# A change to a kernel

A Trainium2 kernel in raw Bass for eight cores. Each change is traced through the code before it is run; then its result is given, and at the end why.

## The inputs

From the reference program:

~~~python
D_MODEL = 1024
BATCH = 1
SEQ = 1024
DEPTH = 1
CHUNK = 64
HEAD_DIM = 64
D_MIX = D_MODEL
ROPE_THETA = 10000.0
NORM_EPS = 1e-6
SUBLN_EPS = 1e-5
NEG_INF = -1e30
SWA_WIDTH = D_MIX // 2
SWA_HEADS = SWA_WIDTH // HEAD_DIM
SWA_KV_HEADS = 2
SWA_GROUP = SWA_HEADS // SWA_KV_HEADS
SWA_WINDOW = 128
SWA_WINDOW_CHUNKS = SWA_WINDOW // CHUNK
DIFF_WIDTH = D_MIX - SWA_WIDTH
DIFF_HEADS = DIFF_WIDTH // (2 * HEAD_DIM)
Q_BLOCK = 128
Q_A = SWA_HEADS * HEAD_DIM
K_A = SWA_KV_HEADS * HEAD_DIM
V_A = SWA_KV_HEADS * HEAD_DIM
G_A = SWA_WIDTH
Q_B = DIFF_HEADS * 2 * HEAD_DIM
K_B = DIFF_HEADS * 2 * HEAD_DIM
V_B = DIFF_HEADS * 2 * HEAD_DIM
G_B = DIFF_WIDTH
IN_COLS = [Q_A, K_A, V_A, G_A, Q_B, K_B, V_B, G_B]
SPLITS = [int(v) for v in np.cumsum(IN_COLS)[:-1]]
D_IN = int(sum(IN_COLS))
kernel_name = "hymba_swa_sink_diffattn_gated_trunk"
_drawn_inputs = setup_inputs
def setup_inputs(seed: int = 0) -> dict:
    key = jax.random.key(seed)
    ks = jax.random.split(key, 12)
    f32 = jnp.float32
    x = jax.random.normal(ks[0], (BATCH, SEQ, D_MODEL), f32)
    norm_w = 1.0 + 0.02 * jax.random.normal(ks[1], (DEPTH, D_MODEL), f32)
    w_in = jax.random.normal(ks[2], (DEPTH, D_MODEL, D_IN), f32) * D_MODEL ** -0.5
    sinks = 0.5 * jax.random.normal(ks[3], (DEPTH, SWA_HEADS), f32)
    lambda_q1 = 0.1 * jax.random.normal(ks[4], (DEPTH, HEAD_DIM), f32)
    lambda_k1 = 0.1 * jax.random.normal(ks[5], (DEPTH, HEAD_DIM), f32)
    lambda_q2 = 0.1 * jax.random.normal(ks[6], (DEPTH, HEAD_DIM), f32)
    lambda_k2 = 0.1 * jax.random.normal(ks[7], (DEPTH, HEAD_DIM), f32)
    subln_w = 1.0 + 0.02 * jax.random.normal(ks[8], (DEPTH, 2 * HEAD_DIM), f32)
    w_o = jax.random.normal(ks[9], (DEPTH, D_MIX, D_MODEL), f32) * D_MIX ** -0.5
    final_norm_w = 1.0 + 0.02 * jax.random.normal(ks[10], (D_MODEL,), f32)
    return {"x": x, "norm_w": norm_w, "w_in": w_in, "sinks": sinks,
            "lambda_q1": lambda_q1, "lambda_k1": lambda_k1,
            "lambda_q2": lambda_q2, "lambda_k2": lambda_k2,
            "subln_w": subln_w, "w_o": w_o, "final_norm_w": final_norm_w}
def setup_inputs(seed=0):
    import zlib
    import numpy as np
    out = dict(_drawn_inputs(seed))
    spreads = {}
    factors = {'norm_w': 3.843,
     'sinks': 64.0,
     'lambda_k1': 5.688,
     'lambda_q2': 6.038,
     'subln_w': 25.096,
     'final_norm_w': 8.493}
    for name, (base, spread) in spreads.items():
        noise = np.random.default_rng([zlib.crc32(name.encode()), seed]).standard_normal(out[name].shape)
        drawn = base * np.exp(spread * noise) if base else spread * noise
        out[name] = __import__('jax').numpy.asarray(drawn.astype(out[name].dtype))
    for name, factor in factors.items():
        out[name] = (out[name] * factor).astype(out[name].dtype)
    return out
~~~

## The kernel

This version passes the check below. Parts that the changes do not touch are left out, as marked.

~~~python
from contextlib import ExitStack
import numpy as np
from concourse import mybir
F32 = mybir.dt.float32
F32R = mybir.dt.float32r
ALU = mybir.AluOpType
ACT = mybir.ActivationFunctionType
AX_X = mybir.AxisListType.X
NCORES = 8
P = 128
S = 1024
D = 1024
HD = 64
CHUNK = 64
KD = D // P
NS = S // P
HALF = 512
NB = 4
NG = 4
NKV = 2
NCHUNK = S // CHUNK
SCALE = HD ** -0.5
LAMBDA_INIT = 0.8 - 0.6
NORM_EPS = 1e-6
SUBLN_EPS = 1e-5
NEG = -1e30
FREQS = HD // 2
QA, KA, VA, GA, QB, KB, VB, GB = 0, 512, 640, 768, 1280, 1792, 2304, 2816
A, B = 0, 1
OWN = NS
N_ROWS = NS + 1
NEAR = (3, 7)
KEYS_OF = (S // 2, S)
ROPES = [("kb", t) for t in range(NS)] + [("qb", 0), ("qa", 0), ("ka", 0), ("ka", 1)]
ROPE_NO = {r: n for n, r in enumerate(ROPES)}
def make_plan():
    plan = []
    def splits(*kinds):
        plan.extend(("split", piece) for piece in kinds)
    plan += [("warm",)]
    splits(("kb", 0), ("x", 0), ("kb", 1), ("x", 1), ("kb", 2), ("x", 2), ("kb", 3), ("x", 3))
    plan += [("first", p) for p in range(KD // 2)] + [("square", 0)]
    splits(("x", 4), ("x", 5), ("x", 6), ("x", 7))
    plan += [("square", 1), ("rope", ROPES[0]), ("square", 2), ("sum", ROPES[0]), ("rope", ROPES[1]), ("square", 3),
             ("sum", ROPES[1])]
    plan += [("keys", 4, 0, KD), ("turn", ROPES[0])]
    coming = {0: ("qb", 0), 1: ("qb", 1), 2: ("qb", 2), 3: ("qb", 3), 4: ("qa", 0)}
    for n in range(5):
        t, half = 5 + n // 2, (n % 2) * KD // 2
        plan += [("rope", ROPES[n + 2]), ("turned", ROPES[n])]
        if n < 4:
            plan += [("square", n + 4)]
        plan += [("sum", ROPES[n + 2]), ("split", coming[n])]
        if n == 3:
            plan += [("half",), ("zero",)]
        plan += [("keys", t, half, half + KD // 2), ("turn", ROPES[n + 1])]
    splits(("qa", 1))
    plan += [("turned", ROPES[5]), ("lambda",), ("keys", 7, KD // 2, KD), ("turn", ROPES[6])]
    plan += [("rope", ROPES[7]), ("turned", ROPES[6]), ("own", "qb", 0, 3), ("sum", ROPES[7]), ("turn", ROPES[7])]
    splits(("qa", 2), ("qa", 3))
    plan += [("own", "qb", 3, 4), ("turned", ROPES[7]), ("rope", ROPES[8]), ("sum", ROPES[8])]
    splits(("ga", 0))
    plan += [("own", "qa", 0, 3), ("turn", ROPES[8])]
    splits(("ga", 1))
    plan += [("own", "qa", 3, 4), ("own", "ga", 0, 2), ("turned", ROPES[8])]
    splits(("ga", 2), ("ga", 3), ("kva", 0), ("kva", 1))
    plan += [("scores", 0), ("max", 0), ("rope", ("qa", 0)), ("exp", 0), ("own", "ga", 2, 4), ("norm", 0),
             ("gate", "ga"), ("scores", 1), ("max", 1), ("sum", ("qa", 0)), ("window", 0),
             ("weights", 0)]
    splits(("gb", 0))
    plan += [("exp", 1), ("weighed", 0), ("parted", 0), ("norm", 1), ("window", 1)]
    splits(("gb", 1), ("gb", 2), ("gb", 3))
    plan += [("weights", 1), ("weighed", 1)]
    splits(("h", 0))
    plan += [("scores", 2), ("wzero",), ("rope", ("ka", 0)), ("rope", ("ka", 1)), ("parted", 1), ("max", 2), ("exp", 2), ("scores", 3),
             ("max", 3), ("norm", 2), ("turn", ("qa", 0)), ("own", "gb", 0, 3), ("turned", ("qa", 0)), ("sum", ("ka", 0)),
             ("sum", ("ka", 1)), ("exp", 3), ("norm", 3)]
    splits(("h", 1))
    plan += [("weights", 2), ("turn", ("ka", 0)), ("turn", ("ka", 1)), ("weights", 3), ("weighed", 2), ("turned", ("ka", 0)),
             ("turned", ("ka", 1)), ("parted", 2), ("own", "gb", 3, 4), ("weighed", 3), ("parted", 3), ("gate", "gb"), ("wscores",),
             ("wsoftmax",)]
    splits(("vb", 0), ("h", 2))
    plan += [("wexp", 0)]
    coming = {0: [("h", 3)], 1: [("vb", 1), ("h", 4)], 2: [("h", 5), ("vb", 2)], 3: [("h", 6), ("h", 7)],
              4: [("vb", 3), ("wo", 6)], 5: [("wo", 7), ("wo", 0)], 6: [("wo", 1), ("wo", 2), ("wo", 3), ("wo", 4)], 7: [("wo", 5)]}
    windows = {0: [("wexp", 1), ("wnorm",)], 1: [("wparts",)], 2: [("wturn",)], 3: [("wvalues",)], 4: [("gateturn",), ("wmix",)]}
    for dt in range(KD):
        plan += [("gather", dt)]
        if dt >= 1:
            plan += [("values", dt - 1)]
        plan += [("gathered", dt)]
        plan += windows.get(dt, [])
        splits(*coming[dt])
    plan += [("out", 0, 0, 3), ("values", KD - 1), ("headsum", 0), ("headsum", 1), ("gated",), ("subnorm", 0), ("subnorm", 1),
             ("out", 1, 0, 3), ("out", 2, 0, 3), ("mixturn", 0), ("out", 3, 0, 3), ("mixturn", 1)]
    plan += [("out", k, c, c + 1) for c in range(3) for k in range(NG, KD)] + [("result",)]
    return plan
PLAN = make_plan()
PIECES = [("rows", st[1]) if st[0] == "square" else st[1] for st in PLAN if st[0] in ("split", "square")]
NP_ = len(PIECES)
NUMBER = {piece: n for n, piece in enumerate(PIECES)}
RAW_SLOTS = 5
EARLY_SLOTS = 8
EARLY_PIECES = PIECES[:4]
EARLY = [(("kb", 0), 0, HALF), (("x", 0), 0, HALF // 2), (("x", 0), HALF // 2, HALF), (("kb", 0), HALF, D), (("x", 0), HALF, D)]
EARLY += [(piece, half * HALF, (half + 1) * HALF) for half in range(2) for piece in EARLY_PIECES[2:]]
BEHIND = len(EARLY_PIECES) + EARLY_SLOTS
def raw_slot(n):
    return (n - BEHIND - 1) % RAW_SLOTS
def raw_before(n):
    earlier = [m for m in (*range(len(EARLY_PIECES)), *range(BEHIND, n)) if (m if m < BEHIND else raw_slot(m)) == raw_slot(n)]
    return PIECES[earlier[-1]] if earlier else None
def early_count(piece, column):
    return next(n for n, (p, first, last) in enumerate(EARLY) if p == piece and first <= column < last) + 1
WARM = 9
PARTED_BY_DVE = (2, 3)
OUT_SHARES = ((0, HALF, 1), (HALF, 3 * HALF // 2, 4), (3 * HALF // 2, D, 2))
STORES = ((0, 5 * D // 8), (5 * D // 8, D))
RINGED = ("qb", "qa", "ga", "kva", "gb", "h", "vb", "wo")
SCALED = ("x", "vb")
IN_NEAR = [("wo", KD - 2), ("wo", KD - 1)]
RING = [piece for piece in PIECES if piece[0] in RINGED and piece not in IN_NEAR]
RING_NO = {piece: n for n, piece in enumerate(RING)}
FIRST_SLOTS, ALL_SLOTS = 6, 7
POOL_LO = []
def ring_slot(n):
    return n % ALL_SLOTS
def ring_before(n):
    earlier = [m for m in range(n) if ring_slot(m) == ring_slot(n)]
    return earlier[-1] if earlier else None
def build(nc, pieces, norm_w, cos_t, sin_t, mask_t, wmask_t, sinks, lam_t, subln_w, final_w, x_own, out):
    with ExitStack() as ctx:
        def keep(name, shape, dt=F32, stack=ctx):
            return stack.enter_context(nc.sbuf_tensor(name, shape, dt))
        raw = keep("raw", [P, RAW_SLOTS, D])
        ring_a = keep("ring_a", [P, FIRST_SLOTS, 2, D], F32R)
        rope_raw = keep("rope_raw", [P, 2, HALF])
        rope_cos = keep("rope_cos", [P, 2, HALF])
        rope_sin = keep("rope_sin", [P, 2, HALF])
        cos = keep("cos", [P, N_ROWS, FREQS])
        sin = keep("sin", [P, N_ROWS, 2, FREQS])
# ... lines 142 to 173 left out
        with ExitStack() as early:
            x_pairs = keep("x_pairs", [P, NS // 2, 2, KD, 2 * P], F32R, early)
            wkb = keep("wkb", [P, 2, KD, HALF], F32R, early)
            with ExitStack() as first:
                raw_early = keep("raw_early", [P, EARLY_SLOTS, D], F32, first)
            kT = keep("kT", [P, 2, NB, S], F32R, early)
        with ExitStack() as middle:
# ... lines 181 to 199 left out
            mixT = keep("mixT", [P, 2, KD, P], F32R, middle)
        with ExitStack() as late:
            keep("at_still", [P, 8, D], F32, late)
            x_mine = keep("x_mine", [P, D], F32, late)
            fin_w = keep("fin_w", [P, D], F32, late)
            ahT = keep("ahT", [P, 2, 2, HALF], F32R, late)
            keep("to_qbd", [P, 6, D], F32, late)
            y = keep("y", [P, D], F32, late)
            mixB = keep("mixB", [P, NB, P], F32, late)
        wprobT = qabd[:].rearrange("p m w j s -> p m w (j s)")
        ps = ctx.enter_context(nc.psum_tensor("ps", [P, 8, HALF], F32))
        def sem(name):
            return ctx.enter_context(nc.semaphore(name))
        early_in = [sem(f"early_in{n}") for n in range(len(EARLY))]
        early_hi = sem("early_hi")
        early_lo = sem("early_lo")
        raw_in = [sem(f"raw_in{b}") for b in range(RAW_SLOTS)]
        raw_early_in = [sem(f"raw_early_in{b}") for b in range(EARLY_SLOTS)]
        norm_in = sem("norm_in")
        table_in = sem("table_in")
        const_in = sem("const_in")
        late_in = sem("late_in")
        const_ok = sem("const_ok")
        hi_ok = sem("hi_ok")
        lo_dve = sem("lo_dve")
        lo_pool = sem("lo_pool")
        square_ok = sem("square_ok")
        rstd_ok = sem("rstd_ok")
        half_ok = sem("half_ok")
        proj_ok = sem("proj_ok")
        ring_used = sem("ring_used")
        evac_ok = sem("evac_ok")
        rope_cos_ok = sem("rope_cos_ok")
        rope_sin_ok = sem("rope_sin_ok")
        rope_ok = sem("rope_ok")
# ... lines 235 to 295 left out
        SPLIT = [p for p in PIECES if p[0] != "rows"]
        plan_splits = [st[1] for st in PLAN if st[0] == "split" and st[1] not in EARLY_PIECES]
        plan_squares = [st[1] for st in PLAN if st[0] == "square"]
        dve_pieces = [p for p in plan_splits if p not in POOL_LO]
        pool_pieces = [p for p in plan_splits if p in POOL_LO]
        assert sorted(plan_splits) == sorted(p for p in SPLIT if p not in EARLY_PIECES)
        assert sorted(plan_squares) == list(range(NS))
        turns = [st[1] for st in PLAN if st[0] == "turn"]
        ropes = [st[1] for st in PLAN if st[0] == "rope"]
        assert ropes == ROPES
        def hi_count(piece):
            return plan_splits.index(piece) + 1
        def wait_split(eng, piece):
            if piece in EARLY_PIECES:
                eng.wait_ge(early_lo, early_count(piece, D - 1))
            elif piece in POOL_LO:
                eng.wait_ge(lo_pool, pool_pieces.index(piece) + 1)
            else:
                eng.wait_ge(lo_dve, dve_pieces.index(piece) + 1)
        def rows_count(t):
            return plan_squares.index(t) + 1
        part_used = []
        for st in PLAN:
            if st[0] == "own":
                part_used += [(st[1], p) for p in range(st[2], min(st[3], 3))]
            if st == ("window", 1):
                part_used.append(("kva", 0))
            if st[0] == "out" and st[1] < NG and st[3] == len(OUT_SHARES):
                part_used.append(("wo", st[1]))
        def released(piece):
            kind, p = piece
            if piece in part_used:
                return ring_used, part_used.index(piece) + 1
            if kind == "h":
                return gather_ok, p + 1
            if kind == "vb":
                return values_ok, 2 * p + 2
            return proj_ok, proj_count(("ka", 1) if kind == "kva" else (kind, 0))
        def ring_of(piece):
            slot = ring_slot(RING_NO[piece])
            return ring_a[:, slot] if slot < FIRST_SLOTS else ring_b[:, slot - FIRST_SLOTS]
        def parts_of(piece):
            kind, p = piece
            if kind == "kb":
                return [wkb[:, part, 2 * p:2 * p + 2, :].rearrange("p k c -> p (k c)") for part in range(2)]
            if kind == "x":
                side, first = slice(p // 4 * P, (p // 4 + 1) * P), 2 * (p % 4)
                return [x_pairs[:, :, part, first:first + 2, side].rearrange("p t k c -> p k t c") for part in range(2)]
            if piece in IN_NEAR:
                first = 4 * IN_NEAR.index(piece)
                return [x_pairs[:, NS // 2 - 1, part, first:first + 4, :].rearrange("p k c -> p (k c)") for part in range(2)]
            return [ring_of(piece)[:, part, :] for part in range(2)]
        def raw_of(piece):
            n = NUMBER[piece]
            return raw_early[:, n - len(EARLY_PIECES), :] if n < BEHIND else raw[:, raw_slot(n), :]
        def columns(piece, source, first, last):
            hi, lo = parts_of(piece)
            if piece[0] != "x":
                return source[:, first:last], hi[:, first:last], lo[:, first:last]
            block, tiles = first // HALF, slice(first % HALF // P, (last - 1) % HALF // P + 1)
            return (source[:, first:last].rearrange("p (t c) -> p t c", c=P), hi[:, block, tiles], lo[:, block, tiles])
        def scaled_runs(piece):
            blocks = ((b * HALF, (b + 1) * HALF) for b in range(2))
            return [(columns(piece, raw_of(piece), first, last), 2 * (piece[1] % 4) + first // HALF) for first, last in blocks]
        def own_rows(part, k):
            return x_pairs[:, NS // 2 - 1, part, k, CHUNK:CHUNK + P]
        KEY_BANK = (0, 1, 2, 3, 5, 7, 0, 1)
        TURN_BANK = {("qb", 0): 5, ("qa", 0): 7, ("ka", 0): 1, ("ka", 1): 1}
        TURN_BANK.update({("kb", t): (6, 4)[t % 2] for t in range(NS)})
        OWN_BANK = {"qb": 2, "qa": 7, "ga": 6, "gb": 6}
        WINDOW_BANK = 7
        GATHER_BANK = (2, 6)
        WSCORE_BANK = (0, 3)
        WTURN_BANK = (1, 4)
        WVALUES_BANK = (7, 5)
        GATE_BANK, O_BANK, MIX_BANK = 4, (0, 3), (5, 7)
        projections = [("kb", t) for t in range(NS // 2)]
        for st in PLAN:
            if st[0] == "keys" and st[3] == KD:
                projections.append(("kb", st[1]))
            if st[0] == "own" and st[3] == 4:
# ... lines 377 to 379 left out
        def proj_count(which):
            return projections.index(which) + 1
        def score_banks(h):
            return ps[:, 3 * (h % 2):3 * (h % 2) + 2, :].rearrange("p b c -> p (b c)"), ps[:, 3 * (h % 2) + 2, :]
        def turn_places(which):
            bank = ps[:, TURN_BANK[which], :]
            if which[0] == "kb":
                frames = slice(which[1] * P, (which[1] + 1) * P)
                yield kT[:, 0, :, frames], kT[:, 1, :, frames], bank.rearrange("p (h s) -> p h s", h=NB)
            elif which[0] == "ka":
                w = which[1]
                yield kaT[:, 0, w, :], kaT[:, 1, w, :], bank[:, w * P:(w + 1) * P]
            else:
                for m in range(2):
                    rows, cols = slice(m * HD, (m + 1) * HD), slice(m * CHUNK, (m + 1) * CHUNK)
                    for level in range(2):
                        src = bank.rearrange("p (h l s) -> p h l s", h=4, l=2)[rows, :, level, :]
                        if which[0] == "qb":
                            yield qbd[rows, 0, :, level, cols], qbd[rows, 1, :, level, cols], src
                        else:
                            yield qabd[rows, 0, level, :, cols], qabd[rows, 1, level, :, cols], src
        def turn_count(which):
            return turns.index(("ka", 1) if which[0] == "ka" else which) + 1
        def pair_out(g):
            return ps[:, O_BANK[g], :].rearrange("p (h m e) -> p h m e", h=2, m=2)
        def wscore(w):
            banks = ps[:, WSCORE_BANK[w]:WSCORE_BANK[w] + 2, :]
            return banks.rearrange("p b (j m s) -> p (b j) m s", j=2, m=2)
        def mix_pair(g):
            return ps[:, MIX_BANK[g], 0:2 * P].rearrange("p (h s) -> p h s", h=2)
        def turned_rest(waits, eng, h):
            for i, (level, first) in enumerate(((B, 0), (A, NS))):
                n = KEYS_OF[level] // P
                waits.wait_ge(at_hi, 2 * h + i + 1)
                eng.tensor_tensor(at[:, 1, 0:n, h, level, :], at_raw[:, first:first + n, :],
                                  at[:, 0, 0:n, h, level, :].bitcast(F32), ALU.subtract).then_inc(at_lo, 1)
        TERMS = ((0, 0), (0, 1), (1, 0))
        block = ctx.enter_context(nc.Block())
        @block.sync
        def _(sp):
            def load(n):
                if n < BEHIND:
                    e = n - len(EARLY_PIECES)
                    sp.dma_start(raw_early[:, e, :], pieces[n]).then_inc(raw_early_in[e], 16)
                    return
                before = raw_before(n)
                if before is not None:
                    if before[0] == "rows":
                        sp.wait_ge(square_ok, rows_count(before[1]))
                    else:
                        wait_split(sp, before)
                sp.dma_start(raw[:, raw_slot(n), :], pieces[n]).then_inc(raw_in[raw_slot(n)], 16)
            for n, (piece, first, last) in enumerate(EARLY):
                cols = slice(first, last)
                sp.dma_start(raw[:, NUMBER[piece], cols], pieces[NUMBER[piece], :, cols]).then_inc(early_in[n], 16)
            for n in range(len(EARLY_PIECES), BEHIND + 1):
                load(n)
            for dst, src in ((cos[:], cos_t), (sin[:], sin_t)):
                sp.dma_start(dst, src).then_inc(table_in, 16)
            for n in range(BEHIND + 1, BEHIND + 4):
                load(n)
            for dst, src in ((lam_in, lam_t.broadcast_to([P, 4, HD])), (sink[:], sinks), (sub_w[:], subln_w.broadcast_to([P, P])),
                             (mask[:], mask_t.broadcast_to([P, 2, HALF // CHUNK])), (wmask[:], wmask_t.broadcast_to([P, 2, 2]))):
                sp.dma_start(dst, src).then_inc(const_in, 16)
            for n in range(BEHIND + 4, NP_):
                load(n)
            sp.wait_ge(weights_ok, NB)
            sp.dma_start(x_mine[:], x_own).then_inc(late_in, 16)
            sp.dma_start(fin_w[:], final_w.broadcast_to([P, D])).then_inc(late_in, 16)
            for n, (first, last) in enumerate(STORES[:-1]):
                sp.wait_ge(res_ok, n + 1)
                sp.dma_start(out[:, first:last], yw[:, first:last]).then_inc(stored, 16)
            sp.wait_ge(stored, 16 * len(STORES))
        @block.tensor
        def _(pe):
            def own(kind, p0, p1):
                for p in range(p0, p1):
                    wait_split(pe, (kind, p))
                    hi_lo = parts_of((kind, p))
                    for k in (2 * p, 2 * p + 1):
                        for n, (a, b) in enumerate(TERMS):
                            w = hi_lo[b][:, (k % 2) * HALF:(k % 2 + 1) * HALF]
                            mm = pe.matmul(ps[:, OWN_BANK[kind], :], own_rows(a, k), w,
                                           start=(k == 0 and n == 0), stop=(k == KD - 1 and n == 2))
                    mm.then_inc(proj_ok if p == 3 else ring_used, 1)
            def keys(t, k):
                for n, (a, b) in enumerate(TERMS):
                    mm = pe.matmul(ps[:, KEY_BANK[t], :], x_pairs[:, t % 4, a, k, t // 4 * P:(t // 4 + 1) * P], wkb[:, b, k, :],
                                   start=(k == 0 and n == 0), stop=(k == KD - 1 and n == 2))
                return mm
            pe.wait_ge(const_ok, 1)
            for st in PLAN:
# ... lines 472 to 474 left out
                if st[0] == "first":
                    p = st[1]
                    for k in (2 * p, 2 * p + 1):
                        for t in range(4):
                            if ("x", p) in EARLY_PIECES:
                                first = (k % 2) * HALF
                                pe.wait_ge(early_lo, max(early_count(("kb", p), first), early_count(("x", p), first + t * P)))
                            elif t == 0 and k % 2 == 0:
                                wait_split(pe, ("kb", p))
                                wait_split(pe, ("x", p))
                            mm = keys(t, k)
                            if k == KD - 1:
                                mm.then_inc(proj_ok, 1)
                if st[0] == "keys":
                    t = st[1]
                    if t == 6:
# ... lines 491 to 493 left out
                    for k in range(st[2], st[3]):
                        if t == 4 and k % 2 == 0:
                            wait_split(pe, ("x", 4 + k // 2))
                        mm = keys(t, k)
                        if k == KD - 1:
                            mm.then_inc(proj_ok, 1)
                if st[0] == "own":
                    if st[2] == 0:
# ... lines 502 to 505 left out
                        if st[1] == "ga":
                            pe.wait_ge(turn_lo, turns.index(("kb", 6)) + 1)
                            pe.wait_ge(turn_hi, turns.index(("kb", 6)) + 1)
                        if st[1] == "gb":
                            pe.wait_ge(silu_ok, 1)
                    own(*st[1:])
                if st[0] == "window":
# ... lines 513 to 525 left out
                    mm.then_inc(proj_ok, 1)
                if st[0] == "turn":
                    which = st[1]
                    n = turns.index(which)
                    pe.wait_ge(rope_ok, ROPE_NO[which] + 1)
                    bank = TURN_BANK[which]
# ... lines 532 to 546 left out
                    else:
                        src = q_a[:] if which[0] == "qa" else rope_cos[:, ROPE_NO[which] % 2, :]
                        for h in range(4):
                            tr = pe.transpose(ps[:, bank, h * P:(h + 1) * P], src[:, h * P:(h + 1) * P], ident[:])
                    tr.then_inc(turn_ok, 1)
                if st[0] == "scores":
                    h = st[1]
                    if h == 0:
                        pe.wait_ge(turn_hi, turns.index(("qb", 0)) + 1)
                        pe.wait_ge(turn_lo, turns.index(("qb", 0)) + 1)
                        pe.wait_ge(evac_ok, ROPE_NO["qb", 0] + 1)
                    if h >= 2:
# ... lines 559 to 575 left out
                if st[0] == "wscores":
                    pe.wait_ge(turn_hi, len(turns))
                    pe.wait_ge(turn_lo, len(turns))
                    for w in range(2):
                        pe.wait_ge(at_raw_ok, 2 * (NB - 1 + w))
# ... lines 581 to 650 left out
                if st[0] == "out":
# ... lines 652 to 660 left out
                    for first, last, bank in OUT_SHARES[st[2]:st[3]]:
# ... lines 662 to 664 left out
                        if k == KD - 1:
                            mm.then_inc(out_ok, 1)
                    if k < NG and st[3] == len(OUT_SHARES):
                        mm.then_inc(ring_used, 1)
        @block.scalar
        def _(act):
            chain = [0]
            def link(ins):
                chain[0] += 1
                ins.then_inc(act_chain, 1)
                act.wait_ge(act_chain, chain[0])
            def copy(out_, in_, scale=1.0):
                return nc.scalar.activation(out_, in_, ACT.Copy, scale=scale)
            def wait_raw(piece):
                n = NUMBER[piece]
                if n < BEHIND:
                    act.wait_ge(raw_early_in[n - len(EARLY_PIECES)], 16)
                else:
                    act.wait_ge(raw_in[raw_slot(n)], 16 * sum(raw_slot(m) == raw_slot(n) for m in range(BEHIND, n + 1)))
                return raw_of(piece)
            for st in PLAN:
                if st[0] == "warm":
                    act.dma_start(nw[:], norm_w).then_inc(norm_in, 16)
                    act.wait_ge(const_ok, 1)
                    copy(lam_s[:, 5:6], ident[:, 0:1])
                if st == ("split", EARLY_PIECES[0]):
                    act.wait_ge(norm_in, 16)
                    for n, (piece, first, last) in enumerate(EARLY):
                        act.wait_ge(early_in[n], 16)
                        src, hi, _ = columns(piece, raw[:, NUMBER[piece], :], first, last)
                        k = 2 * piece[1] + first // HALF
                        copy(hi, src, nw[:, k:k + 1] if piece[0] in SCALED else 1.0).then_inc(early_hi, 1)
                if st[0] == "split" and st[1] not in EARLY_PIECES:
                    piece = st[1]
                    src = wait_raw(piece)
                    if piece in IN_NEAR:
                        act.wait_ge(proj_ok, len(projections))
                    elif piece[0] in RINGED:
                        n = RING_NO[piece]
                        before = ring_before(n)
                        if before is not None:
                            act.wait_ge(*released(RING[before]))
                        if ring_slot(n) >= FIRST_SLOTS:
# ... lines 708 to 711 left out
                    else:
                        ins = copy(parts_of(piece)[0], src)
                    ins.then_inc(hi_ok, 1)
                if st[0] == "square":
                    t = st[1]
                    src = wait_raw(("rows", t))
                    nc.scalar.activation(src, src, ACT.Square, accum_out=ss[:, t:t + 1]).then_inc(square_ok, 1)
                if st[0] == "rope":
                    which = st[1]
                    r = ROPE_NO[which]
                    t = which[1] if which[0] == "kb" else OWN if which[0] in ("qb", "qa") else NEAR[which[1]]
                    if t == OWN:
                        act.wait_ge(half_ok, 1)
                    else:
                        act.wait_ge(rstd_ok, rows_count(t))
                    if r == 0:
                        act.wait_ge(proj_ok, NS // 2)
                    act.wait_ge(proj_ok, proj_count(("ka", 1) if which[0] == "ka" else which))
                    if r >= 2:
                        act.wait_ge(rope_ok, r - 1)
                    if which[0] == "ka":
                        w = which[1]
                        bank = ps[:, WINDOW_BANK, w * 2 * P:(w + 1) * 2 * P]
                        copy(v_a[:, w, :], bank[:, P:2 * P], rstd[:, t:t + 1])
                        copy(rope_raw[:, r % 2, 0:P], bank[:, 0:P], rstd[:, t:t + 1]).then_inc(evac_ok, 1)
                    else:
                        bank = KEY_BANK[which[1]] if which[0] == "kb" else OWN_BANK[which[0]]
                        copy(rope_raw[:, r % 2, :], ps[:, bank, :], rstd[:, t:t + 1]).then_inc(evac_ok, 1)
                if st[0] == "turned":
                    which = st[1]
                    act.wait_ge(turn_ok, turn_count(which))
                    if which == ("qb", 0):
                        act.wait_ge(zero_ok, 1)
                    if which == ("qa", 0):
                        act.wait_ge(wzero_ok, 1)
                    for hi, _, src in turn_places(which):
                        ins = copy(hi, src)
                    ins.then_inc(turn_hi, 1)
                if st[0] == "lambda":
                    act.wait_ge(lam_dot, 2)
                    nc.scalar.activation(lam_s[:, 2:4], lam_s[:, 0:2], ACT.Exp).then_inc(lam_exp, 1)
                if st[0] == "gate":
                    act.wait_ge(half_ok, 1)
                    act.wait_ge(proj_ok, proj_count((st[1], 0)))
                    dst = gate_a if st[1] == "ga" else gate_b
                    nc.scalar.activation(dst[:], ps[:, OWN_BANK[st[1]], :], ACT.Tanh, scale=half_rstd[:, 0:1]).then_inc(tanh_ok, 1)
                if st[0] == "exp":
                    h = st[1]
                    b = h % 2
                    act.wait_ge(max_ok, h + 1)
                    if h >= 2:
                        act.wait_ge(weights_ok, h - 1)
                    sb, sa = score_banks(h)
                    for level, src, first, bias in ((B, sb, 0, 2), (A, sa, S, 3)):
                        ins = nc.scalar.activation(prob[:, b, first:first + KEYS_OF[level]], src, ACT.Exp, scale=SCALE,
                                                   bias=mx[:, b, bias:bias + 1], accum_out=rsum[:, b, level:level + 1])
# ... lines 768 to 837 left out
        def _(dve):
            chain = [0]
            def link(ins):
                chain[0] += 1
                ins.then_inc(dve_chain, 1)
                dve.wait_ge(dve_chain, chain[0])
# ... lines 844 to 846 left out
            for st in PLAN:
                if st == ("split", EARLY_PIECES[0]):
                    for n, (piece, first, last) in enumerate(EARLY):
                        dve.wait_ge(early_hi, n + 1)
                        k = 2 * piece[1] + first // HALF
                        src, hi, lo = columns(piece, raw[:, NUMBER[piece], :], first, last)
                        if piece[0] in SCALED:
                            ins = nc.vector.scalar_tensor_tensor(out=lo, in0=src, scalar=nw[:, k:k + 1], in1=hi.bitcast(F32),
# ... lines 855 to 857 left out
                        ins.then_inc(early_lo, 1)
                if st[0] == "split" and st[1] not in POOL_LO and st[1] not in EARLY_PIECES:
                    piece = st[1]
                    src = raw_of(piece)
                    dve.wait_ge(hi_ok, hi_count(piece))
                    hi, lo = parts_of(piece)
                    if piece[0] in SCALED:
                        for (run, run_hi, run_lo), k in scaled_runs(piece):
                            ins = nc.vector.scalar_tensor_tensor(out=run_lo, in0=run, scalar=nw[:, k:k + 1],
                                                                 in1=run_hi.bitcast(F32), op0=ALU.mult, op1=ALU.subtract)
                    else:
                        ins = nc.vector.tensor_tensor(lo, src, hi.bitcast(F32), ALU.subtract)
                    ins.then_inc(lo_dve, 1)
                if st[0] == "rope":
                    which = st[1]
                    r = ROPE_NO[which]
                    t = which[1] if which[0] == "kb" else OWN if which[0] in ("qb", "qa") else NEAR[which[1]]
                    width = P if which[0] == "ka" else HALF
                    pairs = 2 * width // HD
                    if r == 0:
                        dve.wait_ge(table_in, 32)
                    dve.wait_ge(evac_ok, r + 1)
                    if r >= 2 and ROPES[r - 2][0] in ("qb", "kb"):
                        dve.wait_ge(turn_ok, turns.index(ROPES[r - 2]) + 1)
                    if r >= 2:
                        dve.wait_ge(rope_ok, r - 1)
                    table = cos[:, t, :].unsqueeze(1).broadcast_to([P, pairs, FREQS])
                    by_cos = rope_cos[:, r % 2, 0:width]
                    nc.vector.tensor_tensor(by_cos.rearrange("p (g f) -> p g f", f=FREQS),
                                            rope_raw[:, r % 2, 0:width].rearrange("p (g f) -> p g f", f=FREQS), table,
                                            ALU.mult).then_inc(rope_cos_ok, 1)
                    src = rope_raw[:, r % 2, 0:width].rearrange("p (h m f) -> p h m f", m=2, f=FREQS)
                    dst = rope_sin[:, r % 2, 0:width].rearrange("p (h m f) -> p h m f", m=2, f=FREQS)
                    nc.vector.tensor_tensor(dst, src[:, :, ::-1, :], sin[:, t].unsqueeze(1).broadcast_to([P, width // HD, 2, FREQS]),
                                            ALU.mult).then_inc(rope_sin_ok, 1)
                if st[0] == "sum":
                    which = st[1]
                    r = ROPE_NO[which]
                    width = P if which[0] == "ka" else HALF
                    by_cos = rope_cos[:, r % 2, 0:width]
                    dve.wait_ge(rope_cos_ok, r + 1)
                    dve.wait_ge(rope_sin_ok, r + 1)
                    dst = by_cos if which[0] in ("qb", "kb") else q_a[:] if which[0] == "qa" else k_a[:, which[1], :]
                    nc.vector.tensor_tensor(dst, by_cos, rope_sin[:, r % 2, 0:width], ALU.add).then_inc(rope_ok, 1)
                if st[0] == "turned":
                    which = st[1]
                    dve.wait_ge(turn_hi, turn_count(which))
                    for hi, lo, src in turn_places(which):
                        ins = nc.vector.tensor_tensor(lo, src, hi.bitcast(F32), ALU.subtract)
                    ins.then_inc(turn_lo, 1)
                if st[0] == "lambda":
                    dve.wait_ge(const_in, 16 * 5)
                    for j in range(2):
                        nc.vector.tensor_tensor_reduce(out=lam_junk[:, j], in0=lam_in[:, 2 * j], in1=lam_in[:, 2 * j + 1], scale=1.0,
                                                       scalar=0.0, op0=ALU.mult, op1=ALU.add,
                                                       accum_out=lam_s[:, j:j + 1]).then_inc(lam_dot, 1)
                    nc.vector.tensor_scalar(neg_sink[:], sink[:], -1.0, None, ALU.mult)
                    link(nc.vector.memset(lam_side[0:HD], 1.0))
                    dve.wait_ge(lam_exp, 1)
                    link(nc.vector.tensor_tensor(lam_s[:, 4:5], lam_s[:, 2:3], lam_s[:, 3:4], ALU.subtract))
                    nc.vector.tensor_scalar(lam_side[HD:P], lam_s[HD:P, 4:5], -1.0, -LAMBDA_INIT, ALU.mult,
                                            ALU.add).then_inc(lam_ok, 1)
                if st[0] == "half":
                    dve.wait_ge(rstd_ok, rows_count(NEAR[B]))
                    for side, t in enumerate(NEAR):
                        rows, theirs = (slice(n * CHUNK, (n + 1) * CHUNK) for n in (side, 1 - side))
                        ins = nc.vector.tensor_copy(rstd[rows, OWN:OWN + 1], rstd[theirs, t:t + 1])
                    link(ins)
                    nc.vector.tensor_scalar(half_rstd[:], rstd[:, OWN:OWN + 1], 0.5, None, ALU.mult).then_inc(half_ok, 1)
                if st[0] == "gate":
                    g = ("ga", "gb").index(st[1])
                    dst = (gate_a, gate_b)[g]
                    dve.wait_ge(tanh_ok, g + 1)
                    nc.vector.scalar_tensor_tensor(out=dst[:], in0=dst[:], scalar=1.0, in1=ps[:, OWN_BANK[st[1]], :],
                                                   op0=ALU.add, op1=ALU.mult).then_inc(silu_ok, 1)
                if st[0] == "max":
# ... lines 934 to 961 left out
                if st[0] == "weighed":
# ... lines 963 to 969 left out
                    for src, first, n in ((sb, 0, NS), (sa, NS, NS // 2)):
                        nc.vector.tensor_tensor(at_raw[:, first:first + n, :], src[:, 0:n * HD].rearrange("p (t s) -> p t s", s=HD),
                                                rstd[:, 0:n].unsqueeze(2).broadcast_to([P, n, HD]), ALU.mult).then_inc(at_raw_ok, 1)
                if st[0] == "parted" and st[1] in PARTED_BY_DVE:
                    h = st[1]
                    turned_rest(dve, nc.vector, h)
# ... lines 976 to 1061 left out
        def _(pool):
            chain = [0]
            def link(ins):
                chain[0] += 1
                ins.then_inc(pool_chain, 1)
                pool.wait_ge(pool_chain, chain[0])
            def inverse_root(root, mean, sums, scale, eps, done):
                link(nc.gpsimd.tensor_scalar(mean, sums, scale, eps, ALU.mult, ALU.add))
                nc.gpsimd.tensor_tensor(root, mean, minus_half[:, 0:root.shape[1]], ALU.pow).then_inc(done, 1)
# ... lines 1071 to 1074 left out
            for st in PLAN:
                if st[0] == "split" and st[1] in POOL_LO:
                    piece = st[1]
                    pool.wait_ge(hi_ok, hi_count(piece))
                    hi, lo = parts_of(piece)
                    nc.gpsimd.tensor_tensor(lo, raw_of(piece), hi.bitcast(F32), ALU.subtract).then_inc(lo_pool, 1)
                if st[0] == "square":
                    t = st[1]
# ... lines 1083 to 1087 left out
                if st[0] == "gate":
                    g = ("ga", "gb").index(st[1])
                    pool.wait_ge(silu_ok, g + 1)
                    if g == 0:
                        nc.gpsimd.tensor_scalar(gate_a[:], gate_a[:], half_rstd[:, 0:1], None, ALU.mult).then_inc(gate_ok, 1)
                    else:
                        link(nc.gpsimd.tensor_scalar(gate_b[:], gate_b[:], half_rstd[:, 0:1], 1.0 - LAMBDA_INIT, ALU.mult, ALU.mult))
                        rows = gate_b[:].rearrange("p (h e) -> p h e", h=NB)
                        nc.gpsimd.tensor_tensor(rows, rows, sub_w[:].unsqueeze(1).broadcast_to([P, NB, P]),
                                                ALU.mult).then_inc(gate_ok, 1)
                if st[0] == "parted" and st[1] not in PARTED_BY_DVE:
                    h = st[1]
                    turned_rest(pool, nc.gpsimd, h)
# ... lines 1101 to 1119 left out
def rotary_tables():
    inv_freq = (1.0 / (np.float32(10000.0) ** (np.arange(0, HD, 2, dtype=np.float32) / np.float32(HD)))).astype(np.float32)
    freqs = np.arange(S, dtype=np.float32)[:, None] * inv_freq[None, :]
    c, s = (f(freqs.astype(np.float64)).astype(np.float32) for f in (np.cos, np.sin))
    return c, np.stack([-s, s], axis=1)
def chunk_rows(*chunks):
    return np.concatenate([np.arange(c * CHUNK, (c + 1) * CHUNK) for c in chunks])
def own_rows_of(core):
    return chunk_rows(core, NCHUNK - 1 - core)
def key_chunks(core):
    a, b = core, NCHUNK - 1 - core
    before_a = a - 1 if a > 0 else a + 1
    first = [c for c in range(NCHUNK // 2) if c not in (a, before_a)] + [before_a, a]
    rest = [c for c in range(NCHUNK // 2, NCHUNK) if c not in (b - 1, b)]
    return first + rest[:NCHUNK // 2 - 2] + [b, b - 1]
def core_masks(core):
    a, b = core, NCHUNK - 1 - core
    mask = np.zeros((1, 2, HALF // CHUNK), np.float32)
    slots = np.array(key_chunks(core)).reshape(2, HALF // CHUNK)
    mask[0, A, slots[0] > a] = NEG
    mask[0, B, (slots[1] > b) | (slots[1] < NCHUNK // 2)] = NEG
    wmask = np.zeros((1, 2, 2), np.float32)
    if a == 0:
        wmask[0, A, 0] = NEG
    return mask, wmask
def lay_out(core, x, w_in, w_o):
    keys = x[0][chunk_rows(*key_chunks(core))]
    w = w_in[0].reshape(KD, P, -1)
    xT = np.ascontiguousarray(keys.T).reshape(KD, P, S)
    x_rows = keys.reshape(NS, P, KD, P)
    paired = np.concatenate([np.arange(h * HD, (h + 1) * HD) for j in range(NG) for h in (j, j + NG)])
    columns = {"kb": KB + np.arange(HALF), "qb": QB + np.arange(HALF), "qa": QA + paired, "ga": GA + paired,
               "gb": GB + np.arange(HALF), "vb": VB + np.arange(HALF), "kva": KA + np.arange(2 * P)}
    wo_rows = np.concatenate([paired, HALF + np.arange(HALF)])
    def blocks(a):
        return a.transpose(1, 0, 2).reshape(P, D)
    out = []
    for kind, p in PIECES:
        if kind == "x":
            out.append(blocks(xT[2 * (p % 4):2 * (p % 4) + 2, :, (p // 4) * HALF:(p // 4 + 1) * HALF]))
        elif kind == "rows":
            out.append(keys[p * P:(p + 1) * P])
        elif kind == "h":
            out.append(blocks(x_rows[:, :, p, :]))
# ... lines 1164 to 1169 left out
def kernel(x, norm_w, w_in, sinks, lambda_q1, lambda_k1, lambda_q2, lambda_k2, subln_w, w_o, final_norm_w):
# ... lines 1171 to 1175 left out
    for core in range(NCORES):
# ... lines 1177 to 1194 left out
    args = [nc.dram_tensor(name, a.shape, F32, kind="ExternalInput").ap() for name, a in maps[0].items()]
    args.append(nc.dram_tensor("out", (P, D), F32, kind="ExternalOutput").ap())
# ... lines 1197 to 1199 left out
    for core in range(NCORES):
# ... lines 1201 to 1203 left out
~~~

## The check

Each version is built for the chip and then run in the instruction-level simulator with its race detector on. The run must end, and the outputs must be finite and agree with the reference within bounds. A version can fail by a data race, a semaphore race, a deadlock, NaN or inf, wrong values, a read of memory that it has not written, or a refusal by the build. The simulator fills memory that was never written with NaN and refuses most reads of bytes that still belong to an earlier tile. The race detector takes semaphore waits and drains, with what follows from them, as order. Queue order serves between TensorE's matmuls and transposes, except in the row-tile case below; on another engine it does not order a compute instruction's write after an earlier compute instruction's read, whatever the distance. It also counts as data races, when nothing orders them, two engines on one PSUM bank and 32-partition quadrant, reads included; two matmuls from different row tiles of one tiling mode into one bank and quadrant; and two Pool instructions in which different Q7 cores both read or both write the same 16 partitions, the cores being counted from each operand's start partition. A wait on an engine's compute instruction covers its earlier compute instructions. Most reads of SBUF or PSUM bytes last written under another tensor's name are refused, padding included.

## Change 1, to the kernel above

~~~diff
--- before.py
+++ after.py
@@ -51,11 +51,12 @@
         if n < 4:
             plan += [("square", n + 4)]
         plan += [("sum", ROPES[n + 2]), ("split", coming[n])]
+        plan += {1: [("lamdot",)], 2: [("lamexp",)], 3: [("lambda",)]}.get(n, [])
         if n == 3:
             plan += [("half",), ("zero",)]
         plan += [("keys", t, half, half + KD // 2), ("turn", ROPES[n + 1])]
     splits(("qa", 1))
-    plan += [("turned", ROPES[5]), ("lambda",), ("keys", 7, KD // 2, KD), ("turn", ROPES[6])]
+    plan += [("turned", ROPES[5]), ("keys", 7, KD // 2, KD), ("turn", ROPES[6])]
     plan += [("rope", ROPES[7]), ("turned", ROPES[6]), ("own", "qb", 0, 3), ("sum", ROPES[7]), ("turn", ROPES[7])]
     splits(("qa", 2), ("qa", 3))
     plan += [("own", "qb", 3, 4), ("turned", ROPES[7]), ("rope", ROPES[8]), ("sum", ROPES[8])]
@@ -101,10 +102,12 @@
 NUMBER = {piece: n for n, piece in enumerate(PIECES)}
 RAW_SLOTS = 5
 EARLY_SLOTS = 8
+IN_ROPE = [("x", 5), ("x", 6), ("x", 7)]
 EARLY_PIECES = PIECES[:4]
 EARLY = [(("kb", 0), 0, HALF), (("x", 0), 0, HALF // 2), (("x", 0), HALF // 2, HALF), (("kb", 0), HALF, D), (("x", 0), HALF, D)]
 EARLY += [(piece, half * HALF, (half + 1) * HALF) for half in range(2) for piece in EARLY_PIECES[2:]]
-BEHIND = len(EARLY_PIECES) + EARLY_SLOTS
+BEHIND = len(EARLY_PIECES) + EARLY_SLOTS + len(IN_ROPE)
+NO_WAIT = [piece for piece in PIECES[len(EARLY_PIECES):BEHIND] if piece not in IN_ROPE]
 def raw_slot(n):
     return (n - BEHIND - 1) % RAW_SLOTS
 def raw_before(n):
@@ -113,7 +116,7 @@
 def early_count(piece, column):
     return next(n for n, (p, first, last) in enumerate(EARLY) if p == piece and first <= column < last) + 1
 WARM = 9
-PARTED_BY_DVE = (2, 3)
+PARTED_BY_DVE = (0, 1, 2, 3)
 OUT_SHARES = ((0, HALF, 1), (HALF, 3 * HALF // 2, 4), (3 * HALF // 2, D, 2))
 STORES = ((0, 5 * D // 8), (5 * D // 8, D))
 RINGED = ("qb", "qa", "ga", "kva", "gb", "h", "vb", "wo")
@@ -214,7 +217,7 @@
         early_hi = sem("early_hi")
         early_lo = sem("early_lo")
         raw_in = [sem(f"raw_in{b}") for b in range(RAW_SLOTS)]
-        raw_early_in = [sem(f"raw_early_in{b}") for b in range(EARLY_SLOTS)]
+        raw_early_in = [sem(f"raw_early_in{n}") for n in range(len(EARLY_PIECES), BEHIND)]
         norm_in = sem("norm_in")
         table_in = sem("table_in")
         const_in = sem("const_in")
@@ -347,7 +350,9 @@
             return [ring_of(piece)[:, part, :] for part in range(2)]
         def raw_of(piece):
             n = NUMBER[piece]
-            return raw_early[:, n - len(EARLY_PIECES), :] if n < BEHIND else raw[:, raw_slot(n), :]
+            if piece in IN_ROPE:
+                return (rope_raw, rope_cos, rope_sin)[IN_ROPE.index(piece)][:].rearrange("p r c -> p (r c)")
+            return raw_early[:, NO_WAIT.index(piece), :] if n < BEHIND else raw[:, raw_slot(n), :]
         def columns(piece, source, first, last):
             hi, lo = parts_of(piece)
             if piece[0] != "x":
@@ -420,7 +425,7 @@
             def load(n):
                 if n < BEHIND:
                     e = n - len(EARLY_PIECES)
-                    sp.dma_start(raw_early[:, e, :], pieces[n]).then_inc(raw_early_in[e], 16)
+                    sp.dma_start(raw_of(PIECES[n]), pieces[n]).then_inc(raw_early_in[e], 16)
                     return
                 before = raw_before(n)
                 if before is not None:
@@ -432,16 +437,16 @@
             for n, (piece, first, last) in enumerate(EARLY):
                 cols = slice(first, last)
                 sp.dma_start(raw[:, NUMBER[piece], cols], pieces[NUMBER[piece], :, cols]).then_inc(early_in[n], 16)
-            for n in range(len(EARLY_PIECES), BEHIND + 1):
+            for n in range(len(EARLY_PIECES), BEHIND - 1):
                 load(n)
             for dst, src in ((cos[:], cos_t), (sin[:], sin_t)):
                 sp.dma_start(dst, src).then_inc(table_in, 16)
-            for n in range(BEHIND + 1, BEHIND + 4):
+            for n in range(BEHIND - 1, BEHIND + 2):
                 load(n)
             for dst, src in ((lam_in, lam_t.broadcast_to([P, 4, HD])), (sink[:], sinks), (sub_w[:], subln_w.broadcast_to([P, P])),
                              (mask[:], mask_t.broadcast_to([P, 2, HALF // CHUNK])), (wmask[:], wmask_t.broadcast_to([P, 2, 2]))):
                 sp.dma_start(dst, src).then_inc(const_in, 16)
-            for n in range(BEHIND + 4, NP_):
+            for n in range(BEHIND + 2, NP_):
                 load(n)
             sp.wait_ge(weights_ok, NB)
             sp.dma_start(x_mine[:], x_own).then_inc(late_in, 16)
@@ -726,6 +731,7 @@
                         act.wait_ge(rstd_ok, rows_count(t))
                     if r == 0:
                         act.wait_ge(proj_ok, NS // 2)
+                        act.wait_ge(lo_dve, dve_pieces.index(IN_ROPE[0]) + 1)
                     act.wait_ge(proj_ok, proj_count(("ka", 1) if which[0] == "ka" else which))
                     if r >= 2:
                         act.wait_ge(rope_ok, r - 1)
@@ -747,7 +753,7 @@
                     for hi, _, src in turn_places(which):
                         ins = copy(hi, src)
                     ins.then_inc(turn_hi, 1)
-                if st[0] == "lambda":
+                if st[0] == "lamexp":
                     act.wait_ge(lam_dot, 2)
                     nc.scalar.activation(lam_s[:, 2:4], lam_s[:, 0:2], ACT.Exp).then_inc(lam_exp, 1)
                 if st[0] == "gate":
@@ -876,6 +882,7 @@
                     pairs = 2 * width // HD
                     if r == 0:
                         dve.wait_ge(table_in, 32)
+                        dve.wait_ge(lo_dve, dve_pieces.index(IN_ROPE[-1]) + 1)
                     dve.wait_ge(evac_ok, r + 1)
                     if r >= 2 and ROPES[r - 2][0] in ("qb", "kb"):
                         dve.wait_ge(turn_ok, turns.index(ROPES[r - 2]) + 1)
@@ -905,7 +912,7 @@
                     for hi, lo, src in turn_places(which):
                         ins = nc.vector.tensor_tensor(lo, src, hi.bitcast(F32), ALU.subtract)
                     ins.then_inc(turn_lo, 1)
-                if st[0] == "lambda":
+                if st[0] == "lamdot":
                     dve.wait_ge(const_in, 16 * 5)
                     for j in range(2):
                         nc.vector.tensor_tensor_reduce(out=lam_junk[:, j], in0=lam_in[:, 2 * j], in1=lam_in[:, 2 * j + 1], scale=1.0,
@@ -913,6 +920,7 @@
                                                        accum_out=lam_s[:, j:j + 1]).then_inc(lam_dot, 1)
                     nc.vector.tensor_scalar(neg_sink[:], sink[:], -1.0, None, ALU.mult)
                     link(nc.vector.memset(lam_side[0:HD], 1.0))
+                if st[0] == "lambda":
                     dve.wait_ge(lam_exp, 1)
                     link(nc.vector.tensor_tensor(lam_s[:, 4:5], lam_s[:, 2:3], lam_s[:, 3:4], ALU.subtract))
                     nc.vector.tensor_scalar(lam_side[HD:P], lam_s[HD:P, 4:5], -1.0, -LAMBDA_INIT, ALU.mult,
~~~

### Trace

1. Hunks in order.
- make_plan: `lambda` becomes `lamdot` (n=1), `lamexp` (n=2), `lambda` (n=3, ahead of half/zero).
- Constants: IN_ROPE = x5, x6, x7; BEHIND 12 becomes 15; NO_WAIT is new.
- PARTED_BY_DVE: heads 0 and 1 go from Pool to DVE.
- raw_early_in: 8 semaphores become 11.
- raw_of: x5, x6, x7 stage in rope_raw, rope_cos, rope_sin; other early pieces use NO_WAIT.index.
- SP: load destination and the three load ranges.
- ACT rope r=0: a wait on lo_dve for x5. ACT `lambda` becomes `lamexp`.
- DVE rope r=0: a wait on lo_dve for x7. DVE lambda is divided into lamdot and lambda.

2. Piece numbers. kb0, x0, kb1, x1, kb2, x2, kb3, x3 are 0–7; rows0 is 8; x4–x7 are 9–12; rows1, rows2, rows3 are 13–15; rows4 16, qb0 17, rows5 18, qb1 19, rows6 20, qb2 21, rows7 22, qb3 23. With BEHIND = 15, pieces 4–14 go early. NO_WAIT is kb2, x2, kb3, x3, rows0, x4, rows1, rows2: eight entries, indices 0–7, matching EARLY_SLOTS. raw_early_in has indices 0–10, and `n - len(EARLY_PIECES)` for n = 4..14 gives 0–10. In range, one DMA per semaphore.

3. raw slots: `(n - BEHIND - 1) % 5` gives n=15 slot 4, 16 slot 0, 17 slot 1, 18 slot 2, 19 slot 3, 20 slot 4. Pieces 0–3 occupy slots 0–3. raw_before(15) is None, and slot 4 has no printed earlier user. n=16 waits for kb0, early_lo ≥ 4; n=17 for x0, ≥ 5; n=18 for kb1, ≥ 8; n=19 for x1, ≥ 9. n=20 waits square_ok ≥ 4 (rows3), n=21 square_ok ≥ 5, n=22 the lo_dve of qb0. Each early_lo increment follows a DVE wait on early_hi, so the ACT read is covered too. wait_raw counts from BEHIND, so slot 0 at n=16 expects 16 and at n=21 expects 32. It agrees.

4. SP order: loads 4–13, tables, 14–16, five constants, 17 onward. Every number from 4 to NP_-1 is loaded once. Could the constants arrive too late for lamdot? The only wait ahead of them is load 16's early_lo ≥ 4, met by the first split stage. No cycle there. Later loads wait for pieces lower in the plan.

5. raw_early shares bytes with kT: both are 8192 floats per partition, raw_early being released before kT is allocated. Slot e lies on kT[:, e//4, e%4, :]. rows1 is slot 6 and rows2 is slot 7, both in the lo part. Square 2 comes after rope R0 on ACT, so rope_ok from sum R0 does not cover it. Does anything else order it before the first kT write? ACT's `turned` R0 writes only part 0, slots 0–3: kb2, x2, kb3, x3. Those were read by DVE splits, covered by rope_ok → PE turn → `act.wait_ge(turn_ok, ...)`, and ACT's own reads by hi_ok behind the same DVE splits. Part 1 is written by DVE after `dve.wait_ge(turn_hi, turn_count(which))`; that increment is an ACT instruction later than squares 1 and 2, and a wait covers earlier instructions of the engine. Slot 5 (x4) was read by DVE before sum R0, and the same chain returns to DVE. Closed.

6. x5 in rope_raw. The DMA fills all 1024 columns; ACT waits raw_early_in[10-4]; the later DVE read follows hi_ok. ACT rope r=0 then overwrites rope_raw[:, 0]. plan_splits without early pieces starts kb2, x2, kb3, x3, x4, x5, so the new wait is lo_dve ≥ 6. That DVE split itself waited hi_ok ≥ 6, the ACT copy, so ACT's own read is ordered as well, not merely by queue. Rope r=1 writes the other half later on the same queue, after the same wait.

7. x6 and x7 in rope_cos and rope_sin. DVE rope r=0 writes half 0 of both. The new wait is lo_dve ≥ 8, the x7 split, covering the x6 split. DVE needs this against itself, since queue order does not order a write after an earlier read; the wait supplies it. ACT's reads are covered by hi_ok ≥ 8. Is a DVE wait on its own semaphore a hang? All eight splits come before ("rope", R0) in the plan, so the increments are already issued. POOL_LO is empty, and lo_dve is a single-engine counter.

8. Operands: `[:].rearrange("p r c -> p (r c)")` merges two adjacent 512-float rows to [P, 1024], legal for a DMA and for columns(), which slices and splits by 128. The F32 dtype matches raw_early. Each buffer is read under the name it was written by. For early pieces 0–3 raw_of is never called.

9. Lambda. DVE lamdot (n=1) waits const_in ≥ 80. ACT lamexp (n=2) waits lam_dot ≥ 2, raised by a stage before it. DVE lambda (n=3) waits lam_exp ≥ 1 from n=2. No step waits on a later one. `link(memset)` remains behind neg_sink, and its wait covers the two reductions. The subtraction is still linked before lam_side[HD:P] reads column 4. chain[0] counts in emission order, so half's link after it still agrees. lam_in's DMA has no printed wait in either version, and its read is only earlier. The definitions of lam_in and lam_junk are left out, so an alias in them cannot be settled.

10. Parted 0 and 1 on DVE. turned_rest waits at_hi ≥ 2h+1 and 2h+2, reads at_raw and at hi, writes at lo and adds to at_lo. DVE order: weighed 0, parted 0; then weighed 1, rope ka0, rope ka1, parted 1. Could ACT need a later DVE step before raising at_hi? Ahead of it ACT has exp 1 (max 1 is earlier) and, for head 1, the ka ropes, needing rope_ok ≥ 9 and 10, from the qb and qa sums, both earlier. No cycle in the printed lines. at_lo totals stay at two per head. Prior users of the at bytes: the chain through at_hi reaches ACT's write of at hi, as Pool's did.

11. Question: does weighed h+1 overwrite at_raw while parted h, now on DVE, reads it? The printed kernel already has parted 2 on DVE followed by weighed 3; the waits in weighed are partly left out, lines 963–969. The same code loops over h, and head 3 already needs a completion wait. Likewise Pool loses its at_hi waits; wzero, the next Pool stage after parted 0, has its own lines left out, and nothing printed leans on the removed wait.

12. Space: no new SBUF; three more semaphores, the total not formable.

13. Ranking: nothing printed fails. The riskiest new access is DVE's overwriting of rope_cos and rope_sin where x6 and x7 were staged, closed by `dve.wait_ge(lo_dve, dve_pieces.index(IN_ROPE[-1]) + 1)`, with rows2 under kT closed by turn_hi. What remains is an unseen wait or alias around at_raw, wzero and lam_in. The forecast is a pass.

Verdict before the run: it passes the check (chance of passing: 86 in 100).

### Result

The version passed the check. It also gave the right result on a Trainium2 chip.

## Why change 1 passed

A near version failed with a data race:

~~~text
RaceCondition: Single-core race (core 0)
WRITE(rope_cos) without proper synchronization with prior op READ(rope_cos) which is DVE instruction #22, but this WRITE is only synchronized with DVE instructions through #21.
[cut]
~~~

From that version to this one:

~~~diff
--- before.py
+++ after.py
@@ -883,4 +883,5 @@
                     if r == 0:
                         dve.wait_ge(table_in, 32)
+                        dve.wait_ge(lo_dve, dve_pieces.index(IN_ROPE[-1]) + 1)
                     dve.wait_ge(evac_ok, r + 1)
                     if r >= 2 and ROPES[r - 2][0] in ("qb", "kb"):
~~~

The change stages three pieces of the input x in the rotary buffers: `IN_ROPE` puts x5 in `rope_raw`, x6 in `rope_cos` and x7 in `rope_sin`. The most fragile place is the first DVE rope, which overwrites the buffers that DVE's own split has just read.

The deciding rule is the checker's, as the page states it: on an engine other than TensorE, queue order does not order a write after an earlier read. A wait or an explicit drain must do it.

Without the DVE line, the first rope still waits for `evac_ok`. ACT raised that after its own new wait, `lo_dve` at least 6, which is x5's split. That reaches DVE only through x5; x6 and x7 are splits 7 and 8.

The near version's message fits exactly: a write of `rope_cos` after a read of it by instruction #22, ordered only through #21. The message does not name the stages. Likely #21 is x5's last run, #22 x6's first, and the write is rope 0's `by_cos` product.

`dve.wait_ge(lo_dve, dve_pieces.index(IN_ROPE[-1]) + 1)` waits for 8, so both splits are complete, and the ACT copies behind them through `hi_ok`. It cannot hang, because all eight splits precede the first rope in the plan. Before this change those pieces were never staged in the rope buffers.

The trace in hindsight. The forecast was right. Step 7 decided it: the `lo_dve` count of 8 orders DVE's rope writes after its own reads of x6 and x7, just the line the near version lacked. Step 10's list from weighed 1 to parted 1 omits the h0 split, which is also on DVE. Steps 9, 10 and 11 rested partly on left-out lines: the aliases of `lam_in`, ACT's raising of `at_hi`, the waits in `weighed`, and `wzero` being taken for a Pool stage. The pass settles those doubts for the checker; the chip run shows a right result there, without showing each order.

To carry over. When an input is staged in a buffer that the same engine later overwrites, check for a semaphore wait covering that engine's last read of it; a wait reached through another engine may cover only an earlier piece.
